# A change to a kernel

A Trainium2 kernel in Tile. Each change is traced through the code before it is run; then its result is given, and at the end why.

## The inputs

From the reference program:

~~~python
D_MODEL = 1024
BATCH = 1
SEQ = 512
DEPTH = 1
CTX_LEN = 256
GRID_W = 64
EPS = 1e-6
N_MOD = 9
D_FF = 2816
M_HEADS = 4
M_HD = 128
M_W = M_HEADS * M_HD
CONV_W = 3
CHUNK = 128
POOL_WINDOWS = (2, 4, 8, 16)
POOL_GROUPS = len(POOL_WINDOWS)
POOL_W = 512
POOL_GW = POOL_W // POOL_GROUPS
MIX_W = M_W + POOL_W
M_COLS = 3 * M_W + 4 * M_HEADS
IN_COLS = M_COLS + POOL_W
kernel_name = 'hybrid_mlstm_pool_macaron_dit'
_drawn_inputs = setup_inputs
def setup_inputs(seed: int = 0) -> dict:
    key = jax.random.key(seed)
    ks = jax.random.split(key, 24)
    nrm = lambda k, shape, s: jax.random.normal(k, shape, jnp.float32) * s
    f_base = jnp.linspace(3.0, 6.0, M_HEADS, dtype=jnp.float32)
    return {
        'x': nrm(ks[0], (BATCH, SEQ, D_MODEL), 1.0),
        'c': nrm(ks[1], (BATCH, D_MODEL), 1.0),
        'ctx': nrm(ks[2], (BATCH, CTX_LEN, D_MODEL), 1.0),
        'c_ctx': nrm(ks[3], (D_MODEL,), 1.0),
        'w_mod': nrm(ks[4], (DEPTH, D_MODEL, N_MOD * D_MODEL), D_MODEL ** -0.5),
        'b_mod': nrm(ks[5], (DEPTH, N_MOD * D_MODEL), 0.02),
        'norm_pre': 1.0 + nrm(ks[6], (DEPTH, 3, D_MODEL), 0.05),
        'norm_post': 1.0 + nrm(ks[7], (DEPTH, 3, D_MODEL), 0.05),
        'ffn_w_in': nrm(ks[8], (DEPTH, 2, D_MODEL, 2 * D_FF), D_MODEL ** -0.5),
        'ffn_w_out': nrm(ks[9], (DEPTH, 2, D_FF, D_MODEL), D_FF ** -0.5),
        'w_in': nrm(ks[10], (DEPTH, D_MODEL, IN_COLS), D_MODEL ** -0.5),
        'w_out': nrm(ks[11], (DEPTH, MIX_W, D_MODEL), MIX_W ** -0.5),
        'conv_w': nrm(ks[12], (DEPTH, CONV_W, M_W), CONV_W ** -0.5),
        'conv_b': nrm(ks[13], (DEPTH, M_W), 0.02),
        'w_q': nrm(ks[14], (DEPTH, M_HEADS, M_HD, M_HD), M_HD ** -0.5),
        'w_k': nrm(ks[15], (DEPTH, M_HEADS, M_HD, M_HD), M_HD ** -0.5),
        'i_bias': nrm(ks[16], (DEPTH, 2, M_HEADS), 0.1),
        'f_bias': f_base + nrm(ks[17], (DEPTH, 2, M_HEADS), 0.1),
        'head_norm': 1.0 + nrm(ks[18], (DEPTH, M_W), 0.05),
        'pool_w': nrm(ks[19], (DEPTH, POOL_GROUPS, POOL_GW, POOL_GW), POOL_GW ** -0.5),
        'pool_scale': 1.0 + nrm(ks[20], (DEPTH, POOL_W), 0.1),
    }
def setup_inputs(seed=0):
    import zlib
    import numpy as np
    out = dict(_drawn_inputs(seed))
    spreads = {}
    factors = {'conv_b': 4.894, 'i_bias': 8.0, 'head_norm': 4.97}
    for name, (base, spread) in spreads.items():
        noise = np.random.default_rng([zlib.crc32(name.encode()), seed]).standard_normal(out[name].shape)
        drawn = base * np.exp(spread * noise) if base else spread * noise
        out[name] = __import__('jax').numpy.asarray(drawn.astype(out[name].dtype))
    for name, factor in factors.items():
        out[name] = (out[name] * factor).astype(out[name].dtype)
    return out
~~~

## The kernel

This version passes the check below. Parts that the changes do not touch are left out, as marked.

~~~python
from contextlib import ExitStack
import concourse.bass as bass
import concourse.tile as tile
from concourse import mybir
from concourse._compat import with_exitstack
from concourse.masks import make_identity
F32 = mybir.dt.float32
F32R = mybir.dt.float32r
BF16 = mybir.dt.bfloat16
AF = mybir.ActivationFunctionType
ALU = mybir.AluOpType
PSUM = bass.MemoryType.PSUM
DRAM = bass.MemoryType.DRAM
P = 128
D = 1024
KD = D // P
DFF = 2816
NF = DFF // P
NCTX = 256
NLAT = 512
NT = NCTX + NLAT
NTT = NT // P
NH = 4
M_W = 512
GCOL = 3 * M_W
PCOL = GCOL + 16
EPS = 1e-6
# ... lines 28 to 33 stand in the diff
               pool_scale, pool_inv, out, dbg=None):
    nc = tc.nc
    V, S, G, T = nc.vector, nc.scalar, nc.gpsimd, nc.tensor
    load = nc.sync.dma_start
    dbg = dbg or {}
    const = ctx.enter_context(tc.tile_pool(name="const", bufs=1))
    ypool = ctx.enter_context(tc.tile_pool(name="ypool", bufs=1))
    wpool = ctx.enter_context(tc.tile_pool(name="wpool", bufs=8))
    rpool = ctx.enter_context(tc.tile_pool(name="rpool", bufs=4))
    spool = ctx.enter_context(tc.tile_pool(name="spool", bufs=8))
    dpool = ctx.enter_context(tc.tile_pool(name="dpool", bufs=1, space=DRAM))
    ps_a = ctx.enter_context(tc.tile_pool(name="ps_a", bufs=4, space=PSUM))
    ps_z = ctx.enter_context(tc.tile_pool(name="ps_z", bufs=2, space=PSUM))
    ps_t = ctx.enter_context(tc.tile_pool(name="ps_t", bufs=2, space=PSUM))
    def pa():
        return ps_a.tile([P, 512], F32, tag="a", name="pa")
    def pz():
        return ps_z.tile([P, 512], F32, tag="z", name="pz")
    def pt():
        return ps_t.tile([P, 512], F32, tag="t", name="pt")
    def raw():
        return rpool.tile([P, D], F32, tag="raw", name="raw")
    def small(n=8):
        return spool.tile([P, 8], F32, tag="sm", name="sm")[:, 0:n]
    def sub_to(eng, out_ap, a, b):
        eng.tensor_tensor(out=out_ap, in0=a, in1=b, op=ALU.subtract)
    def split_w(src, pool=wpool, tag="win", lo_eng=V):
        hi = pool.tile([P, D], F32R, tag=tag, name=tag + "h")
        lo = pool.tile([P, D], F32R, tag=tag, name=tag + "l")
        S.copy(hi, src)
        sub_to(lo_eng, lo, src, hi.bitcast(F32))
        return hi, lo
    def mm3(out_ap, wh, wl, xh, xl, first, last):
        T.matmul(out_ap, lhsT=wh, rhs=xh, start=first, stop=False)
        T.matmul(out_ap, lhsT=wl, rhs=xh, start=False, stop=False)
        T.matmul(out_ap, lhsT=wh, rhs=xl, start=False, stop=last)
# ... lines 70 to 73 left out
    def kc(t, n=P):
        return t.rearrange("p (k c) -> p k c", c=n)
    ident = const.tile([P, P], F32, name="ident")
    make_identity(nc, ident)
    ones_r = const.tile([P, P], F32R, name="ones_r")
    ones = const.tile([P, P], F32, name="ones")
# ... lines 80 to 95 left out
    T.transpose(out=ppc[:, 0:64], in_=prow, identity=ident[0:64, 0:64])
    pcol = const.tile([P, 64], F32, name="pcol")
    V.tensor_copy(pcol, ppc[:, 0:64])
    sc = const.tile([P, 16], F32, name="sc")
    S.activation(out=sc, in_=pcol[:, 0:16], func=AF.Silu)
# ... lines 101 to 104 left out
    def power(ms, n):
        r = small(n)
        G.tensor_tensor(out=r, in0=ms, in1=mhalf[:, 0:n], op=ALU.pow)
        return r
    def square_to(ssq, src, junk):
        S.activation(out=junk, in_=src, func=AF.Square, scale=D ** -0.5, accum_out=ssq)
    def rstd1(src, junk):
        ms = small(1)
        square_to(ms, src, junk)
        m2 = small(1)
        G.tensor_scalar(out=m2, in0=ms, scalar1=EPS, scalar2=None, op0=ALU.add)
        return power(m2, 1)
    def rstd2(halves):
        m2 = small(1)
        G.tensor_scalar(out=m2, in0=halves[:, 0:1], scalar1=halves[:, 1:2], scalar2=EPS, op0=ALU.add, op1=ALU.add)
        return power(m2, 1)
    yh = ypool.tile([P, KD, NT], F32R, name="yh")
    yl = ypool.tile([P, KD, NT], F32R, name="yl")
# ... lines 123 to 129 stand in the diff
                cs = slice(h * 512, (h + 1) * 512)
                V.scalar_tensor_tensor(out=z[:, cs], in0=z[:, cs], scalar=r, in1=gc[:, cs], op0=ALU.mult, op1=ALU.mult)
                V.tensor_add(z[:, cs], z[:, cs], xr[:, cs])
                load(store[:, cs], z[:, cs])
            return
        V.scalar_tensor_tensor(out=z, in0=z, scalar=r, in1=gc, op0=ALU.mult, op1=ALU.mult)
        V.tensor_add(z, z, xr)
        if store is not None:
            load(store, z)
        r2 = rstd1(z, junk)
# ... lines 140 to 157 stand in the diff
        load(tl, rows[key].broadcast_to([P, D]))
        return tl
    def columns(name, keys):
        n = len(keys)
        crow = spool.tile([32, P], F32, tag="crow", name="crow", bufs=1)
        for i, key in enumerate(keys):
            load(crow[8 * i:8 * i + 8, :], rows[key].rearrange("o (k p) -> (o k) p", p=P))
        p = pt()
        T.transpose(out=p[:, 0:8 * n], in_=crow[0:8 * n, :], identity=ident[0:8 * n, 0:8 * n])
# ... lines 167 to 169 left out
    class Ffn:
        def __init__(self, wi, wo_ap, tiles, c_lo, c_hi, pool, done, filler, junk):
            self.wi, self.wo_ap, self.tiles, self.c_lo, self.pool = wi, wo_ap, tiles, c_lo, pool
            self.done, self.filler, self.junk = done, filler, junk
            self.ncol = c_hi - c_lo
            self.g, self.w = {}, {}
# ... lines 176 to 193 left out
        def block(self, f, c0, n):
            qs = (pa(), pa())
            for i in range(2):
                wh, wl = self.w[f][i]
# ... lines 198 to 206 left out
        def out_g(self, fs, first, last):
            ws = []
# ... lines 209 to 213 left out
            for i, t in enumerate(self.tiles):
                halves = small(2)
                for h in range(2):
                    q = pz()
                    cols = slice(h * 512, (h + 1) * 512)
                    for j, f in enumerate(fs):
                        gh, gl = self.g[f]
                        wh, wl = ws[j]
# ... lines 222 to 231 left out
        def run(self, blocks_of, started=()):
            groups = [list(range(2 * i, min(NF, 2 * i + 2))) for i in range((NF + 1) // 2)]
            for i, gr in enumerate(groups):
# ... lines 235 to 237 left out
                if i == 0:
                    self.z = self.pool.tile([P, len(self.tiles), D], F32, tag="z", name="z", bufs=1)
                else:
                    self.out_g(groups[i - 1], i == 1, False)
            self.out_g(groups[-1], False, True)
    with ExitStack() as sx:
        pool = sx.enter_context(tc.tile_pool(name="ffn1", bufs=6))
        def m4(dt=F32):
            return pool.tile([P, D], dt, tag="m4", name="m4")
        junk = pool.tile([P, D], BF16, name="junk", bufs=1)
        chain = {}
        def done1(t, z, halves):
# ... lines 250 to 274 stand in the diff
            for ty in range(2):
# ... lines 276 to 282 stand in the diff
                        o = pr[0:4, ty * 256:(ty + 1) * 256]
                        T.matmul(o, lhsT=sc4[:, k], rhs=kc(wh, 256)[:, j], start=(k == 0), stop=False)
                        T.matmul(o, lhsT=sc4[:, k], rhs=kc(wl, 256)[:, j], start=False, stop=(k == KD - 1))
                S.copy(rowt[:, ty * 256:(ty + 1) * 256], pr[0:4, ty * 256:(ty + 1) * 256])
            pc = pt()
            for j in range(4):
                T.matmul(pc[:, 2 * j:2 * j + 2], lhsT=rowt[:, j * P:(j + 1) * P], rhs=sel4, start=True, stop=True)
            pcv = pc[:, 0:8].rearrange("p (t k s) -> p t k s", t=2, k=2)
            ks = slice(2 * q, 2 * q + 2)
            bview = pcol[:, 16:32].rearrange("p (t k) -> p t k", t=2)
            for ty in range(2):
                V.tensor_tensor(out=ab[:, ty, ks, :], in0=pcv[:, ty],
                                in1=bview[:, ty, ks].rearrange("p (k o) -> p k o", o=1).broadcast_to([P, 2, 2]),
                                op=ALU.add)
# ... lines 297 to 307 stand in the diff
                f1.weights(q)
            for f, (c0, n), qs in early:
                if q >= f:
                    f1.accumulate(f, c0, n, qs, range(0, 2 * q + 2) if q == f else range(2 * q, 2 * q + 2))
        for f, (c0, n), qs in early:
            f1.gate(f, c0, n, qs)
        f1.block(1, *blocks1[1])
        def mod_steps():
            for blk, streams in ((2, (0, 1)), (3, (0, 1)), (4, (0, 1)), (5, (0,)), (6, (0,)), (7, (0,)), (8, (0,))):
                accs = {}
                for st in streams:
# ... lines 319 to 329 left out
                for st in streams:
# ... lines 331 to 336 left out
                    for h in range(2):
                        cols = slice(h * 512, (h + 1) * 512)
# ... lines 339 to 341 left out
                        if ty == 0:
                            S.copy(res[:, cols], p)
                        elif ty == 1:
                            V.scalar_tensor_tensor(out=res[:, cols], in0=p, scalar=1.0, in1=gb[:, cols],
                                                   op0=ALU.add, op1=ALU.mult)
                        else:
                            V.scalar_tensor_tensor(out=res[:, cols], in0=p, scalar=(1.0 if j == 1 else 0.5),
                                                   in1=gb[:, cols], op0=ALU.mult, op1=ALU.mult)
                    row = dpool.tile([1, D], F32, name=f"row{blk}_{st}")
                    rows[(blk, st)] = row
                    load(row, res[0:1, :])
# ... lines 353 to 360 stand in the diff
            chain["g"] = [bc_row(m4(), (2, st)) for st in range(2)]
            cols = columns("ycol1", [(4, 0), (3, 0), (4, 1), (3, 1)])
            chain["y"] = [(cols[0], cols[1]), (cols[2], cols[3])]
        f1.run(lambda f: blocks1, started=(0, 1))
    if "y1" in dbg:
        load(dbg["y1"], yh.bitcast(F32))
    with ExitStack() as sx:
        pool = sx.enter_context(tc.tile_pool(name="mix", bufs=1))
        def h4(dt=F32):
            return pool.tile([P, D], dt, tag="h4", name="h4", bufs=HB)
        vx = pool.tile([P, NTT, NH, P + 1], F32, name="vx")
        V.memset(vx[:, :, :, P:P + 1], 1.0)
        wv = []
        for q in range(4):
            r = raw()
            load(kc(r, 512), w_in[q * 256:(q + 1) * 256, M_W:2 * M_W].rearrange("(k p) c -> p k c", p=P))
            wh, wl = split_w(r)
            wv += [(kc(wh, 512)[:, j], kc(wl, 512)[:, j]) for j in range(2)]
        for t in range(NTT):
            q = pa()
            ts = slice(t * P, (t + 1) * P)
# ... lines 382 to 387 stand in the diff
        gb = const.tile([P, 1], F32, name="gb")
        V.memset(gb, 0.0)
        for j in range(4):
            cs = GCOL + 4 * j
            load(rgv[:, :, 32 * j:32 * j + 4], w_in[:, cs:cs + 4].rearrange("(k p) c -> p k c", p=P))
            src = i_bias if j < 2 else f_bias
            load(gb[32 * j:32 * j + 4, :], src[j % 2:j % 2 + 1, :].rearrange("d h -> h d"))
        wh, wl = split_w(rg)
        wh, wl = kc(wh), kc(wl)
        R = 64
        ir, fr, tr, rst, br, dr, mu = (h4() for _ in range(7))
        for c0, n in ((0, 384), (384, 384)):
# ... lines 400 to 407 left out
        V.scalar_tensor_tensor(out=t_, in0=f_, scalar=-1.0, in1=f_, op0=ALU.mult, op1=ALU.max)
        S.activation(out=t_, in_=t_, func=AF.Exp, scale=-1.0)
        S.activation(out=t_, in_=t_, func=AF.Ln, bias=ones[0:R, 0:1], scale=1.0)
        V.scalar_tensor_tensor(out=f_, in0=f_, scalar=0.0, in1=t_, op0=ALU.min, op1=ALU.subtract)
# ... lines 412 to 418 left out
        V.tensor_tensor_scan(out=br[lo, 0:NT], data0=rst[lo, 0:NT], data1=fr[lo, 0:NT], initial=0.0,
                             op0=ALU.mult, op1=ALU.add)
        V.tensor_tensor_scan(out=br[hi, 0:NT][:, ::-1], data0=rst[hi, 0:NT][:, ::-1], data1=fr[hi, 0:NT][:, ::-1],
                             initial=0.0, op0=ALU.mult, op1=ALU.add)
# ... lines 423 to 427 left out
        V.tensor_tensor_scan(out=mu[lo, 0:NT], data0=dr[lo, 0:NT], data1=ir[lo, 0:NT], initial=0.0,
                             op0=ALU.add, op1=ALU.max)
        V.tensor_tensor_scan(out=mu[hi, 0:NCTX][:, ::-1], data0=dr[hi, 0:NCTX][:, ::-1], data1=ir[hi, 0:NCTX][:, ::-1],
                             initial=0.0, op0=ALU.add, op1=ALU.max)
        V.tensor_tensor_scan(out=mu[hi, NCTX:NT][:, ::-1], data0=dr[hi, NCTX:NT][:, ::-1],
                             data1=ir[hi, NCTX:NT][:, ::-1], initial=mu[hi, 0:1], op0=ALU.add, op1=ALU.max)
        mc = const.tile([R, 18], F32, name="mc")
# ... lines 435 to 441 left out
        V.tensor_copy(mcv[hi, 12:18], ch(mu, 32, R)[:, :, 0:1])
        V.tensor_sub(mc[:, 6:12], mc[:, 0:6], mc[:, 12:18])
        S.activation(out=mc[:, 6:12], in_=mc[:, 6:12], func=AF.Exp)
        V.tensor_sub(ch(tr), ch(ir), mcv[:, 12:18].broadcast_to([R, 6, P]))
        S.activation(out=t_, in_=t_, func=AF.Exp)
        V.tensor_copy(tr[R:2 * R, 0:NT], i_)
        LA = slice(NCTX, NT)
        V.tensor_add(br[0:R, LA], br[0:R, LA], mu[0:R, LA])
        S.activation(out=br[0:R, LA], in_=br[0:R, LA], func=AF.Exp, scale=-1.0)
        negmu = pool.tile([R, 2, NLAT], F32R, name="negmu")
# ... lines 452 to 484 stand in the diff
                        channel_multiplier=-1)
        G.affine_select(out=masks[:, 1], in_=masks[:, 1], pattern=[[-1, P]], compare_op=ALU.is_ge, fill=0.0, base=0,
                        channel_multiplier=1)
        wqk = pool.tile([P, 2, NH, P], F32, name="wqk")
        load(wqk[:, 0], w_q.rearrange("h d e -> d h e"))
# ... lines 490 to 495 stand in the diff
            S.copy(m[:, 0:512], src)
            V.tensor_sub(m[:, 512:1024], src, m[:, 0:512].bitcast(F32))
            mix[k] = m
# ... lines 499 to 522 stand in the diff
                l, r = (1, 0) if lv == 2 else (lv // 4, lv // 4)
                if lv == win:
                    m = 0
                    o = h4().rearrange("p (r c) -> p r c", c=GW)
                    G.memset(o[:, 0:4], 0.0)
                    G.memset(o[:, 12:16], 0.0)
                    dst = o[:, 4:12, :]
                else:
                    m = (win - lv) // 2
                    o = h4()[:, 0:GROWS * PW].rearrange("p (r c) -> p r c", c=PW)
                    dst = o[:, :, 8 - m:8 + GW + m]
# ... lines 534 to 536 left out
            if win <= GROWS:
                lv = 2
                while lv <= win:
                    l, r = (1, 0) if lv == 2 else (lv // 4, lv // 4)
                    m = (win - lv) // 2
                    o = h4().rearrange("p (r c) -> p r c", c=GW)
                    padd(o[:, 4 - m:12 + m], src[:, 4 - m - l:12 + m - l], src[:, 4 - m + r:12 + m + r])
                    src = o
                    lv *= 2
                tot = src[:, 4:12]
            else:
                o = h4().rearrange("p (r c) -> p r c", c=GW)
                padd(o[:, 0:4], src[:, 4:8], src[:, 8:12])
                padd(o[:, 4:6], o[:, 0:2], o[:, 2:4])
                padd(o[:, 6:7], o[:, 4:5], o[:, 5:6])
# ... lines 552 to 573 stand in the diff
            S.activation(out=u0, in_=up[:, 0:770], func=AF.Identity, scale=pcol[:, 40 + h:41 + h],
                         bias=pcol[:, 52 + h:53 + h])
            for j in (1, 2):
# ... lines 577 to 640 stand in the diff
                    cs = slice(j * P, (j + 1) * P)
                    V.tensor_scalar(out=ex[:, cs], in0=q[:, cs], scalar1=tcol[:, 2 + j, 1, d, h:h + 1], scalar2=0.0,
# ... lines 643 to 744 stand in the diff
        gc2 = pool.tile([P, D], F32, name="gc2", bufs=1)
        bc_row(gc2, (8, 0))
# ... lines 747 to 753 stand in the diff
        'conv_w', 'conv_b', 'w_q', 'w_k', 'i_bias', 'f_bias', 'head_norm', 'pool_w', 'pool_scale']
_SHAPES = {
    'x': (NLAT, D), 'c': (KD, P), 'ctx': (NCTX, D), 'c_ctx': (KD, P), 'w_mod': (D, 9 * D), 'b_mod': (9, D),
    'norm_pre': (3, D), 'norm_post': (3, D), 'ffn_w_in': (2, D, 2 * DFF), 'ffn_w_out': (2, DFF, D),
    'w_in': (D, PCOL + 512), 'w_out': (D, D), 'conv_w': (12, P), 'conv_b': (4, P), 'w_q': (4, P, P),
    'w_k': (4, P, P), 'i_bias': (2, 4), 'f_bias': (2, 4), 'head_norm': (4, P), 'pool_w': (4, P, P),
    'pool_scale': (4, P),
# ... lines 761 to 768 left out
def kernel(**inputs):
# ... lines 770 to 775 left out
    arrays, args = {}, []
    def give(name, a):
        arrays[f"in_{name}_dram"] = a
        args.append(nc.dram_tensor(f"in_{name}_dram", a.shape, _mybir.dt.from_np(a.dtype), kind="ExternalInput").ap())
# ... lines 780 to 782 left out
    args.append(nc.dram_tensor("out_0_dram", (1, NLAT, D), F32, kind="ExternalOutput").ap())
# ... lines 784 to 787 left out
~~~

## The check

Each version is built for the chip and then run in the instruction-level simulator with its race detector on. The run must end, and the outputs must be finite and agree with the reference within bounds. A version can fail by a data race, a semaphore race, a deadlock, NaN or inf, wrong values, a read of memory that it has not written, or a refusal by the build. The simulator fills memory that was never written with NaN and refuses most reads of bytes that still belong to an earlier tile. Tile gives a tile its slot at its first write; tiles of one tag take their slots in the order in which the code first writes them, while other ready work may be reordered; a deadlock over slots is found when the kernel is built.

## Change 1, to the kernel above

~~~diff
--- before.py
+++ after.py
@@ -28,6 +28,7 @@
 WINDOWS = (2, 4, 8, 16)
 GROWS, GW = 8, 64
 HB = 16
+F = (3.5, 4.0, 4.0, 3.0, 3.5)
 @with_exitstack
 def tile_layer(ctx: ExitStack, tc: tile.TileContext, x, c, ctxt, c_ctx, w_mod, b_mod, norm_pre, norm_post,
                ffn_w_in, ffn_w_out, w_in, w_out, conv_w, conv_b, w_q, w_k, i_bias, f_bias, head_norm, pool_w,
@@ -123,7 +124,7 @@
     rows = {}
     x1_d = [dpool.tile([P, D], F32, name=f"x1_{t}") for t in range(4)]
     x2_d = [dpool.tile([P, D], F32, name=f"x2_{t}") for t in range(4)]
-    def ada_tile(t, z, halves, xr, gc, store, nxt, junk):
+    def ada_tile(t, z, halves, xr, gc, store, nxt, junk, half):
         r = rstd2(halves)
         if nxt is None:
             for h in range(2):
@@ -140,18 +141,18 @@
         V.tensor_scalar_mul(xr, z, r2)
         scale, shift = nxt
         ts = slice(t * P, (t + 1) * P)
-        yf = z if store is None else raw()
         for q in range(2):
+            yf = half()
             p = pt()
             for j in range(4):
                 k = 4 * q + j
                 T.transpose(out=p[:, j * P:(j + 1) * P], in_=xr[:, k * P:(k + 1) * P], identity=ident)
             for j in range(4):
                 k = 4 * q + j
-                S.activation(out=yf[:, k * P:(k + 1) * P], in_=p[:, j * P:(j + 1) * P], func=AF.Identity,
+                S.activation(out=yf[:, j * P:(j + 1) * P], in_=p[:, j * P:(j + 1) * P], func=AF.Identity,
                              scale=scale[:, k:k + 1], bias=shift[:, k:k + 1])
             ks = slice(4 * q, 4 * q + 4)
-            ysrc = kc(yf[:, q * 512:(q + 1) * 512])
+            ysrc = kc(yf)
             S.copy(yh[:, ks, ts], ysrc)
             V.tensor_sub(yl[:, ks, ts], ysrc, yh[:, ks, ts].bitcast(F32))
     def bc_row(tl, key):
@@ -250,25 +251,30 @@
             if not chain:
                 begin_chain()
             st = 1 if t < 2 else 0
-            xr = raw()
+            xr = m4()
             load(xr, ctxt[t * P:(t + 1) * P, :] if t < 2 else x[(t - 2) * P:(t - 1) * P, :])
-            ada_tile(t, z, halves, xr, chain["g"][st], None if t < 2 else x1_d[t - 2], chain["y"][st], junk)
+            ada_tile(t, z, halves, xr, chain["g"][st], None if t < 2 else x1_d[t - 2], chain["y"][st], junk,
+                     lambda: pool.tile([P, 512], F32, tag="s", name="yf", bufs=2))
         blocks1 = ((0, 384), (384, 384))
         f1 = Ffn(ffn_w_in[0], ffn_w_out[0], range(NTT), 0, NT, pool, done1, lambda: filler(), junk)
-        xnT = pool.tile([P, KD, NT], F32, tag="z", name="xnT", bufs=1)
-        for t in range(NTT):
-            xt = m4()
-            load(xt, ctxt[t * P:(t + 1) * P, :] if t < 2 else x[(t - 2) * P:(t - 1) * P, :])
-            r = rstd1(xt, junk)
-            V.tensor_scalar_mul(xt, xt, r)
-            for q in range(2):
-                p = pt()
-                for j in range(4):
-                    k = 4 * q + j
-                    T.transpose(out=p[:, j * P:(j + 1) * P], in_=xt[:, k * P:(k + 1) * P], identity=ident)
-                S.copy(xnT[:, 4 * q:4 * q + 4, t * P:(t + 1) * P], kc(p))
+        def normalise():
+            xnT = pool.tile([P, KD, NT], F32, tag="z", name="xnT", bufs=1)
+            for t in range(NTT):
+                xt = m4()
+                load(xt, ctxt[t * P:(t + 1) * P, :] if t < 2 else x[(t - 2) * P:(t - 1) * P, :])
+                r = rstd1(xt, junk)
+                V.tensor_scalar_mul(xt, xt, r)
+                for q in range(2):
+                    p = pt()
+                    for j in range(4):
+                        k = 4 * q + j
+                        T.transpose(out=p[:, j * P:(j + 1) * P], in_=xt[:, k * P:(k + 1) * P], identity=ident)
+                    S.copy(xnT[:, 4 * q:4 * q + 4, t * P:(t + 1) * P], kc(p))
+            return xnT
         ab = const.tile([P, 2, KD, 2], F32, name="ab")
         early = [(0, blocks1[0], (pa(), pa())), (0, blocks1[1], (pa(), pa())), (1, blocks1[0], (pz(), pz()))]
+        def mod_load(r, cs, kh):
+            return load(kc(r, 256), w_mod[kh * 512:(kh + 1) * 512, cs:cs + 256].rearrange("(k p) c -> p k c", p=P))
         for q in range(4):
             pr = pt()
             rowt = spool.tile([4, 512], F32, tag="rowt", name="rowt", bufs=2)
@@ -276,7 +282,7 @@
                 for kh in range(2):
                     r = raw()
                     cs = ty * D + q * 256
-                    load(kc(r, 256), w_mod[kh * 512:(kh + 1) * 512, cs:cs + 256].rearrange("(k p) c -> p k c", p=P))
+                    last_load = mod_load(r, cs, kh)
                     wh, wl = split_w(r, pool=pool, tag="wo")
                     for j in range(4):
                         k = kh * 4 + j
@@ -297,11 +303,13 @@
             V.scalar_tensor_tensor(out=ab[:, 1, ks, :], in0=ab[:, 1, ks, :], scalar=1.0,
                                    in1=pcol[:, 32 + 2 * q:34 + 2 * q].rearrange("p (k o) -> p k o", o=1).broadcast_to([P, 2, 2]),
                                    op0=ALU.add, op1=ALU.mult)
+            if q == 0:
+                xnT = normalise()
             for k in range(2 * q, 2 * q + 2):
                 for st, c0, n in ((1, 0, NCTX), (0, NCTX, NLAT)):
                     v = xnT[:, k, c0:c0 + n]
-                    V.tensor_scalar(out=v, in0=v, scalar1=ab[:, 1, k, st:st + 1], scalar2=ab[:, 0, k, st:st + 1],
-                                    op0=ALU.mult, op1=ALU.add)
+                    S.activation(out=v, in_=v, func=AF.Identity, scale=ab[:, 1, k, st:st + 1],
+                                 bias=ab[:, 0, k, st:st + 1])
                 S.copy(yh[:, k], xnT[:, k])
                 sub_to(V, yl[:, k], xnT[:, k], yh[:, k].bitcast(F32))
             if q < 2:
@@ -353,8 +361,9 @@
                     yield
         steps = mod_steps()
         def filler():
-            for _ in range(4):
-                next(steps, None)
+            with tc.issue_after(last_load.ins):
+                for _ in range(4):
+                    next(steps, None)
         def begin_chain():
             for _ in steps:
                 pass
@@ -382,6 +391,14 @@
             for k in range(KD):
                 mm3(q, yh[:, k, ts], yl[:, k, ts], wv[k][0], wv[k][1], k == 0, k == KD - 1)
             S.copy(vx[:, t, :, 0:P], kc(q))
+        def mm(*args, **kw):
+            return tc.keep_in_program_order(T.matmul(*args, **kw))
+        def tp(**kw):
+            return tc.keep_in_program_order(T.transpose(**kw))
+        def mm3p(out_ap, wh, wl, xh, xl, first, last):
+            mm(out_ap, lhsT=wh, rhs=xh, start=first, stop=False)
+            mm(out_ap, lhsT=wl, rhs=xh, start=False, stop=False)
+            mm(out_ap, lhsT=wh, rhs=xl, start=False, stop=last)
         rg = raw()
         rgv = kc(rg)
         G.memset(rg, 0.0)
@@ -452,33 +469,6 @@
         V.tensor_scalar_mul(mu[0:R, LA], mu[0:R, LA], -1.0)
         S.copy(negmu[:, 0], mu[0:R, LA])
         V.tensor_sub(negmu[:, 1], mu[0:R, LA], negmu[:, 0].bitcast(F32))
-        tcol = pool.tile([P, 6, 2, 2, 4], F32, name="tcol")
-        for half in range(2):
-            p = pt()
-            for j in range(3):
-                T.transpose(out=p[:, j * P:(j + 1) * P], in_=tr[:, (3 * half + j) * P:(3 * half + j + 1) * P],
-                            identity=ident)
-            for a in range(2):
-                V.tensor_copy(tcol[:, 3 * half:3 * half + 3, a],
-                              p[:, 0:384].rearrange("p (c a d r) -> p c a d r", c=3, a=2, d=2)[:, :, a, :, 0:4])
-        gcol = pool.tile([P, 4, 2, 4], F32, name="gcol")
-        p = pt()
-        for j in range(4):
-            T.transpose(out=p[:, j * R:(j + 1) * R], in_=br[0:R, NCTX + j * P:NCTX + (j + 1) * P],
-                        identity=ident[0:R, 0:R])
-        V.tensor_copy(gcol, p[:, 0:4 * R].rearrange("p (c d r) -> p c d r", c=4, d=2)[:, :, :, 0:4])
-        selm = ident[0:R, 0:R].rearrange("p (d r) -> p d r", d=2)[:, :, 0:4]
-        sel = pool.tile([R, 8], F32R, name="sel")
-        bd = pool.tile([R, 8, 12], F32, name="bd")
-        for d in range(2):
-            V.tensor_copy(sel[:, 4 * d:4 * d + 4], selm[:, d])
-            V.tensor_tensor(out=bd[:, 4 * d:4 * d + 4],
-                            in0=selm[:, d].rearrange("p (r o) -> p r o", o=1).broadcast_to([R, 4, 12]),
-                            in1=mc[:, 0:12].rearrange("p (o a) -> p o a", o=1).broadcast_to([R, 4, 12]), op=ALU.mult)
-        p = pt()
-        T.matmul(p[:, 0:96], lhsT=ones[0:R, :], rhs=bd.rearrange("p a b -> p (a b)"), start=True, stop=True)
-        cs_b = pool.tile([P, 8, 12], F32, name="cs_b")
-        V.tensor_copy(cs_b.rearrange("p a b -> p (a b)"), p[:, 0:96])
         masks = pool.tile([P, 2, P], F32, name="masks")
         G.memset(masks, 1.0)
         G.affine_select(out=masks[:, 0], in_=masks[:, 0], pattern=[[1, P]], compare_op=ALU.is_ge, fill=0.0, base=0,
@@ -490,6 +480,34 @@
         load(wqk[:, 1], w_k.rearrange("h d e -> d h e"))
         wp = pool.tile([P, NH, P], F32, name="wp")
         load(wp, pool_w.rearrange("g d e -> d g e"))
+        tcol = pool.tile([P, 6, 2, 2, 4], F32, name="tcol")
+        gcol = pool.tile([P, 4, 2, 4], F32, name="gcol")
+        sel = pool.tile([R, 8], F32R, name="sel")
+        bd = pool.tile([R, 8, 12], F32, name="bd")
+        cs_b = pool.tile([P, 8, 12], F32, name="cs_b")
+        def rows_to_columns():
+            for half in range(2):
+                p = pt()
+                for j in range(3):
+                    tp(out=p[:, j * P:(j + 1) * P], in_=tr[:, (3 * half + j) * P:(3 * half + j + 1) * P],
+                                identity=ident)
+                for a in range(2):
+                    V.tensor_copy(tcol[:, 3 * half:3 * half + 3, a],
+                                  p[:, 0:384].rearrange("p (c a d r) -> p c a d r", c=3, a=2, d=2)[:, :, a, :, 0:4])
+            p = pt()
+            for j in range(4):
+                tp(out=p[:, j * R:(j + 1) * R], in_=br[0:R, NCTX + j * P:NCTX + (j + 1) * P],
+                            identity=ident[0:R, 0:R])
+            V.tensor_copy(gcol, p[:, 0:4 * R].rearrange("p (c d r) -> p c d r", c=4, d=2)[:, :, :, 0:4])
+            selm = ident[0:R, 0:R].rearrange("p (d r) -> p d r", d=2)[:, :, 0:4]
+            for d in range(2):
+                V.tensor_copy(sel[:, 4 * d:4 * d + 4], selm[:, d])
+                V.tensor_tensor(out=bd[:, 4 * d:4 * d + 4],
+                                in0=selm[:, d].rearrange("p (r o) -> p r o", o=1).broadcast_to([R, 4, 12]),
+                                in1=mc[:, 0:12].rearrange("p (o a) -> p o a", o=1).broadcast_to([R, 4, 12]), op=ALU.mult)
+            p = pt()
+            mm(p[:, 0:96], lhsT=ones[0:R, :], rhs=bd.rearrange("p a b -> p (a b)"), start=True, stop=True)
+            V.tensor_copy(cs_b.rearrange("p a b -> p (a b)"), p[:, 0:96])
         mix = {}
         def to_mix(k, src):
             m = h4(F32R)
@@ -499,24 +517,26 @@
         def project(q, wts, c0, n):
             wh, wl = wts
             for k in range(KD):
-                mm3(q[:, 0:n], wh[:, k], wl[:, k], yh[:, k, c0:c0 + n], yl[:, k, c0:c0 + n], k == 0, k == KD - 1)
-        def cols(c0):
+                mm3p(q[:, 0:n], wh[:, k], wl[:, k], yh[:, k, c0:c0 + n], yl[:, k, c0:c0 + n], k == 0, k == KD - 1)
+                yield n * 1.275e-3
+        def wcols(c0):
             wh, wl = split_w(load_cols(w_in, c0))
             return kc(wh), kc(wl)
         PW = GW + 16
+        idhs, ups, uas, ogs = {}, {}, {}, {}
+        def padd(o, a, b):
+            G.tensor_tensor(out=o, in0=a, in1=b, op=ALU.add)
         def pool_front(g):
             win = WINDOWS[g]
-            wts = cols(PCOL + g * P)
-            q = pa()
-            project(q, wts, NCTX, NLAT)
+            wts = wcols(PCOL + g * P)
             A = h4()[:, 0:GROWS * PW].rearrange("p (r c) -> p r c", c=PW)
             G.memset(A, 0.0)
-            S.copy(A[:, :, 8:8 + GW], kc(q, GW))
             idh = h4()
             inv, dh = kc(idh[:, 0:512], GW), kc(idh[:, 512:1024], GW)
             load(idh[:, 0:512], pool_inv[g:g + 1, :].broadcast_to([P, NLAT]))
-            def padd(o, a, b):
-                G.tensor_tensor(out=o, in0=a, in1=b, op=ALU.add)
+            q = pa()
+            yield from project(q, wts, NCTX, NLAT)
+            S.copy(A[:, :, 8:8 + GW], kc(q, GW))
             src = A
             lv = 2
             while lv <= win:
@@ -552,22 +572,23 @@
                 tot = o[:, 6:7, :].broadcast_to([P, GROWS, GW])
             G.tensor_tensor(out=inv, in0=tot, in1=inv, op=ALU.mult)
             G.tensor_tensor(out=dh, in0=inv, in1=A[:, :, 8:8 + GW], op=ALU.subtract)
-            return idh
-        def pool_back(g, idh):
+            idhs[g] = idh
+        def pool_back(g):
+            idh = idhs.pop(g)
             q = pz()
-            T.matmul(q, lhsT=wp[:, g], rhs=idh[:, 512:1024], start=True, stop=True)
+            mm(q, lhsT=wp[:, g], rhs=idh[:, 512:1024], start=True, stop=True)
             mf = idh[:, 0:512]
             S.activation(out=mf, in_=q, func=AF.Identity, scale=pcol[:, 60 + g:61 + g])
             to_mix(NH + g, mf)
         DKS = float(P) ** -0.5
-        def head_front(h):
-            wts = cols(h * P)
+        def head_u(h):
+            wts = wcols(h * P)
             up = h4()
             for c0, c1 in ((0, 1), (257, 259), (771, 772)):
                 V.memset(up[:, c0:c1], 0.0)
             for c0, n, o in ((0, NCTX, 1), (NCTX, NLAT, 259)):
                 q = pa()
-                project(q, wts, c0, n)
+                yield from project(q, wts, c0, n)
                 S.copy(up[:, o:o + n], q[:, 0:n])
             ua = h4()
             u0 = ua[:, 0:770]
@@ -577,64 +598,83 @@
                 V.scalar_tensor_tensor(out=u0, in0=up[:, j:j + 770], scalar=pcol[:, 40 + 4 * j + h:41 + 4 * j + h],
                                        in1=u0, op0=ALU.mult, op1=ALU.add)
             S.activation(out=u0, in_=u0, func=AF.Silu)
-            uc = [ua[:, t * P:(t + 1) * P] for t in range(2)] + [ua[:, 258 + t * P:258 + (t + 1) * P] for t in range(4)]
-            ul = ua[:, 258:770]
-            qk = h4()
-            qT, kT = qk[:, 0:512], qk[:, 512:1024]
+            uas[h] = ua
+        def out_gate(h):
+            wts = wcols(2 * M_W + h * P)
             q = pa()
-            T.matmul(q, lhsT=wqk[:, 0, h], rhs=ul, start=True, stop=True)
-            S.copy(qT, q)
-            q = pa()
-            T.matmul(q, lhsT=wqk[:, 1, h], rhs=ul, start=True, stop=True)
-            S.mul(kT, q, DKS)
-            kn = pool.tile([P, 6, P], F32, tag="kn", name="kn", bufs=2)
-            for half in range(2):
-                q = pa()
-                for j in range(3):
-                    T.matmul(q[:, j * P:(j + 1) * P], lhsT=uc[3 * half + j], rhs=wqk[:, 1, h], start=True, stop=True)
-                S.mul(kn[:, 3 * half:3 * half + 3], kc(q[:, 0:384]), DKS)
-            sm = h4()
-            q = pa()
-            for j in range(4):
-                T.matmul(q[:, j * P:(j + 1) * P], lhsT=kT[:, j * P:(j + 1) * P], rhs=qT[:, j * P:(j + 1) * P],
-                         start=True, stop=True)
-            for d in range(2):
-                V.tensor_tensor(out=kc(sm[:, d * 512:(d + 1) * 512]), in0=kc(q),
-                                in1=masks[:, d].rearrange("p (o t) -> p o t", o=1).broadcast_to([P, 4, P]),
-                                op=ALU.mult)
-            return qT, kn, sm
-        def out_gate(h):
-            wts = cols(2 * M_W + h * P)
-            q = pa()
-            project(q, wts, NCTX, NLAT)
+            yield from project(q, wts, NCTX, NLAT)
             og = pool.tile([P, 512], F32, tag="og", name="og", bufs=2)
             S.activation(out=og, in_=q, func=AF.Tanh, scale=0.5)
             V.tensor_scalar(out=og, in0=og, scalar1=0.5, scalar2=0.5, op0=ALU.mult, op1=ALU.add)
-            return og
-        def core(h, fr_):
-            qT, kn, sm = fr_
-            hm = h4()
-            hs = hm[:, 0:512]
-            for d in range(2):
-                dh = 4 * d + h
-                sd = sm[:, d * 512:(d + 1) * 512]
-                order = (0, 1, 2, 3, 4, 5) if d == 0 else (1, 0, 5, 4, 3, 2)
+            ogs[h] = og
+        queue = []
+        def fill(us):
+            while us > 0 and queue:
+                c = next(queue[0], None)
+                if c is None:
+                    queue.pop(0)
+                elif c == 0:
+                    return
+                else:
+                    us -= c
+        class Head:
+            def __init__(self, h):
+                self.h = h
+                self.st, self.qw = {}, {}
+            def queries(self):
+                h = self.h
+                ua = uas.pop(h)
+                uc = [ua[:, o:o + P] for o in (0, P, 258, 258 + P, 258 + 2 * P, 258 + 3 * P)]
+                ul = ua[:, 258:770]
+                qk = h4()
+                self.qT, self.kT = qk[:, 0:512], qk[:, 512:1024]
+                q = pz()
+                mm(q, lhsT=wqk[:, 0, h], rhs=ul, start=True, stop=True)
+                S.copy(self.qT, q)
+                q = pz()
+                mm(q, lhsT=wqk[:, 1, h], rhs=ul, start=True, stop=True)
+                S.mul(self.kT, q, DKS)
+                self.kn = pool.tile([P, 6, P], F32, tag="kn", name="kn", bufs=2)
+                for half in range(2):
+                    q = pt()
+                    for j in range(3):
+                        mm(q[:, j * P:(j + 1) * P], lhsT=uc[3 * half + j], rhs=wqk[:, 1, h], start=True, stop=True)
+                    S.mul(self.kn[:, 3 * half:3 * half + 3], kc(q[:, 0:384]), DKS)
+            def scores(self):
+                sm = h4()
+                q = pz()
+                for j in range(4):
+                    cs = slice(j * P, (j + 1) * P)
+                    mm(q[:, cs], lhsT=self.kT[:, cs], rhs=self.qT[:, cs], start=True, stop=True)
+                self.sd = [sm[:, d * 512:(d + 1) * 512] for d in range(2)]
+                for d in range(2):
+                    V.tensor_tensor(out=kc(self.sd[d]), in0=kc(q),
+                                    in1=masks[:, d].rearrange("p (o t) -> p o t", o=1).broadcast_to([P, 4, P]),
+                                    op=ALU.mult)
+                self.hm = h4()
+            def states(self, d):
+                h, dh = self.h, 4 * d + self.h
+                order = (0, 1, 2, 3, 4) if d == 0 else (1, 0, 5, 4, 3)
                 wk = h4()[:, 0:6 * P]
-                V.tensor_tensor(out=kc(wk), in0=kn, in1=tcol[:, :, 0, d, h:h + 1].broadcast_to([P, 6, P]), op=ALU.mult)
+                V.tensor_tensor(out=kc(wk), in0=self.kn, in1=tcol[:, :, 0, d, h:h + 1].broadcast_to([P, 6, P]),
+                                op=ALU.mult)
                 kv = [pt(), pt()]
+                parts = [kv[ci // 3][:, (ci % 3) * (P + 1):(ci % 3 + 1) * (P + 1)] for ci in range(5)]
                 for ci in range(5):
-                    o = kv[ci // 3][:, (ci % 3) * (P + 1):(ci % 3 + 1) * (P + 1)]
-                    T.matmul(o, lhsT=kc(wk)[:, order[ci]], rhs=vx[:, order[ci], h], start=True, stop=True)
+                    mm(parts[ci], lhsT=kc(wk)[:, order[ci]], rhs=vx[:, order[ci], h], start=True, stop=True)
                 st = pool.tile([P, 5, P + 1], F32, tag="st", name="st", bufs=2)
-                S.copy(st[:, 0], kv[0][:, 0:P + 1])
+                S.copy(st[:, 0], parts[0])
                 for ci in range(1, 5):
-                    o = kv[ci // 3][:, (ci % 3) * (P + 1):(ci % 3 + 1) * (P + 1)]
                     V.scalar_tensor_tensor(out=st[:, ci], in0=st[:, ci - 1],
-                                           scalar=cs_b[:, dh, 6 + order[ci]:7 + order[ci]], in1=o,
+                                           scalar=cs_b[:, dh, 6 + order[ci]:7 + order[ci]], in1=parts[ci],
                                            op0=ALU.mult, op1=ALU.add)
+                self.st[d] = st
+            def decays(self, d):
+                h, dh = self.h, 4 * d + self.h
                 q = pz()
-                T.matmul(q, lhsT=sel[:, dh:dh + 1].broadcast_to([R, P]), rhs=negmu[:, 0], start=True, stop=False)
-                T.matmul(q, lhsT=sel[:, dh:dh + 1].broadcast_to([R, P]), rhs=negmu[:, 1], start=False, stop=True)
+                lhs = sel[:, dh:dh + 1].broadcast_to([R, P])
+                mm(q, lhsT=lhs, rhs=negmu[:, 0], start=True, stop=False)
+                mm(q, lhsT=lhs, rhs=negmu[:, 1], start=False, stop=True)
                 eq = h4()
                 ex, qw = eq[:, 0:512], eq[:, 512:1024]
                 for j in range(4):
@@ -643,102 +683,129 @@
                                     op0=ALU.add, op1=ALU.min)
                     S.activation(out=qw[:, cs], in_=q[:, cs], func=AF.Exp, bias=cs_b[:, dh, 2 + j:3 + j], scale=1.0)
                 S.activation(out=ex, in_=ex, func=AF.Exp)
-                V.tensor_mul(sd, sd, ex)
-                V.tensor_mul(qw, qw, qT)
+                V.tensor_mul(self.sd[d], self.sd[d], ex)
+                V.tensor_mul(qw, qw, self.qT)
+                self.qw[d] = qw
+            def outputs(self, d):
+                h = self.h
+                hs, sd, qw, st = self.hm[:, 0:512], self.sd[d], self.qw[d], self.st[d]
                 dn = small(4)
-                for js, nn in ((range(0, 3), 3), (range(3, 4), 1)):
+                for j0, nn in ((0, 3), (3, 1)):
                     q = pt()
-                    j0 = js[0]
-                    for i, jj in enumerate(js):
-                        j = jj if d == 0 else 3 - jj
+                    for i in range(nn):
+                        j = j0 + i if d == 0 else 3 - j0 - i
                         cs = slice(j * P, (j + 1) * P)
                         o = q[:, i * (P + 1):(i + 1) * (P + 1)]
-                        T.matmul(o, lhsT=sd[:, cs], rhs=vx[:, 2 + j, h], start=True, stop=False)
-                        T.matmul(o, lhsT=qw[:, cs], rhs=st[:, 1 + jj], start=False, stop=True)
+                        mm(o, lhsT=sd[:, cs], rhs=vx[:, 2 + j, h], start=True, stop=False)
+                        mm(o, lhsT=qw[:, cs], rhs=st[:, 1 + j0 + i], start=False, stop=True)
                     den = q[:, 0:nn * (P + 1)].rearrange("p (c e) -> p c e", e=P + 1)[:, :, P:P + 1]
-                    gs = gcol[:, j0:j0 + nn, d, h:h + 1] if d == 0 else gcol[:, ::-1][:, j0:j0 + nn, d, h:h + 1]
+                    gs = (gcol if d == 0 else gcol[:, ::-1])[:, j0:j0 + nn, d, h:h + 1]
                     dv = dn[:, j0:j0 + nn].rearrange("p (c e) -> p c e", e=1)
                     V.scalar_tensor_tensor(out=dv, in0=den, scalar=-1.0, in1=gs, op0=ALU.mult, op1=ALU.max)
                     V.tensor_tensor(out=dv, in0=dv, in1=den, op=ALU.max)
                     V.reciprocal(dv, dv)
-                    for i, jj in enumerate(js):
-                        j = jj if d == 0 else 3 - jj
+                    for i in range(nn):
+                        j = j0 + i if d == 0 else 3 - j0 - i
                         cs = slice(j * P, (j + 1) * P)
                         o = q[:, i * (P + 1):i * (P + 1) + P]
                         if d == 0:
-                            S.mul(hs[:, cs], o, dn[:, jj:jj + 1])
+                            S.mul(hs[:, cs], o, dn[:, j0 + i:j0 + i + 1])
                         else:
-                            V.scalar_tensor_tensor(out=hs[:, cs], in0=o, scalar=dn[:, jj:jj + 1], in1=hs[:, cs],
-                                                   op0=ALU.mult, op1=ALU.add)
-            return hm
-        def head_back(h, hm, og):
-            hs, mf = hm[:, 0:512], hm[:, 512:1024]
-            ssq = small(4)
-            for j in range(4):
-                cs = slice(j * P, (j + 1) * P)
-                S.activation(out=mf[:, cs], in_=hs[:, cs], func=AF.Square, accum_out=ssq[:, j:j + 1])
-            ms = small(4)
-            G.tensor_scalar(out=ms, in0=ssq, scalar1=1.0 / P, scalar2=EPS, op0=ALU.mult, op1=ALU.add)
-            r = power(ms, 4)
-            V.tensor_tensor(out=kc(hs), in0=kc(hs), in1=r.rearrange("p (c e) -> p c e", e=1).broadcast_to([P, 4, P]),
-                            op=ALU.mult)
-            q = pz()
-            for j in range(4):
-                cs = slice(j * P, (j + 1) * P)
-                T.transpose(out=q[:, cs], in_=hs[:, cs], identity=ident)
-            V.scalar_tensor_tensor(out=mf, in0=q, scalar=pcol[:, 56 + h:57 + h], in1=og, op0=ALU.mult, op1=ALU.mult)
-            to_mix(h, mf)
-        order_g = (3, 2, 1, 0)
-        fr_q = [head_front(0)]
-        pd = {order_g[0]: pool_front(order_g[0])}
-        for h in range(NH):
-            if h + 1 < NH:
-                fr_q.append(head_front(h + 1))
-            hm = core(h, fr_q.pop(0))
-            og = out_gate(h)
-            if h + 1 < NH:
-                pd[order_g[h + 1]] = pool_front(order_g[h + 1])
-            head_back(h, hm, og)
-            pool_back(order_g[h], pd.pop(order_g[h]))
+                            V.scalar_tensor_tensor(out=hs[:, cs], in0=o, scalar=dn[:, j0 + i:j0 + i + 1],
+                                                   in1=hs[:, cs], op0=ALU.mult, op1=ALU.add)
+            def norm(self):
+                hs, mf = self.hm[:, 0:512], self.hm[:, 512:1024]
+                ssq = small(4)
+                for j in range(4):
+                    cs = slice(j * P, (j + 1) * P)
+                    S.activation(out=mf[:, cs], in_=hs[:, cs], func=AF.Square, accum_out=ssq[:, j:j + 1])
+                ms = small(4)
+                G.tensor_scalar(out=ms, in0=ssq, scalar1=1.0 / P, scalar2=EPS, op0=ALU.mult, op1=ALU.add)
+                r = power(ms, 4)
+                V.tensor_tensor(out=kc(hs), in0=kc(hs),
+                                in1=r.rearrange("p (c e) -> p c e", e=1).broadcast_to([P, 4, P]), op=ALU.mult)
+            def back(self):
+                h, hs, mf = self.h, self.hm[:, 0:512], self.hm[:, 512:1024]
+                q = pz()
+                for j in range(4):
+                    cs = slice(j * P, (j + 1) * P)
+                    tp(out=q[:, cs], in_=hs[:, cs], identity=ident)
+                V.scalar_tensor_tensor(out=mf, in0=q, scalar=pcol[:, 56 + h:57 + h], in1=ogs.pop(h),
+                                       op0=ALU.mult, op1=ALU.mult)
+                to_mix(h, mf)
+        wsh, qs0 = {}, []
+        def wout_weights(half, ks):
+            cols = slice(half * 512, (half + 1) * 512)
+            r = raw()
+            for j, k in enumerate(ks):
+                load(r[:, j * 512:(j + 1) * 512], w_out[k * P:(k + 1) * P, cols])
+            wh, wl = split_w(r)
+            for j, k in enumerate(ks):
+                wsh[(half, k)] = (kc(wh, 512)[:, j], kc(wl, 512)[:, j])
+        def zmm(q, t, k, half, first, last):
+            m = mix[k]
+            (mm3 if half else mm3p)(q, m[:, t * P:(t + 1) * P], m[:, 512 + t * P:512 + (t + 1) * P], *wsh[(half, k)], first, last)
+        KORDER = (7, 6, 0, 5, 1, 2, 4, 3)
+        def out_half0():
+            for i, k in enumerate(KORDER[:-1]):
+                if i % 2 == 0:
+                    wout_weights(0, KORDER[i:i + 2])
+                if not qs0:
+                    qs0.extend(pa() for _ in range(4))
+                while k not in mix:
+                    yield 0
+                for t in range(4):
+                    zmm(qs0[t], t, k, 0, i == 0, False)
+                    yield 0.65
+        ALL = 1e9
+        heads = [Head(h) for h in range(NH)]
+        queue += [head_u(0), pool_front(3), head_u(1)]
+        fill(ALL)
+        heads[0].queries()
+        queue += [out_gate(0), pool_front(2), head_u(2), out_gate(1), pool_front(1), head_u(3), out_gate(2), pool_front(0),
+                  out_gate(3), out_half0()]
+        rows_to_columns()
+        for h, hd in enumerate(heads):
+            if h:
+                hd.queries()
+                heads[h - 1].back()
+            fill(F[0])
+            hd.states(0)
+            hd.scores()
+            hd.decays(0)
+            hd.decays(1)
+            fill(F[1])
+            hd.states(1)
+            fill(F[2])
+            hd.outputs(0)
+            pool_back(3 - h)
+            fill(F[3])
+            hd.outputs(1)
+            hd.norm()
+            fill(F[4] if h < 3 else 9.0)
+        heads[3].back()
+        fill(ALL)
         junk = pool.tile([P, D], BF16, tag="kn", name="junk2", bufs=2)
         zt = [h4() for _ in range(4)]
         gc = bc_row(h4(), (5, 0))
         ycol2 = columns("ycol2", [(7, 0), (6, 0)])
         halves = [small(2) for _ in range(4)]
-        korder = (7, 6, 0, 5, 1, 4, 2, 3)
         for half in range(2):
             cols = slice(half * 512, (half + 1) * 512)
-            ws = {}
-            for a in range(0, 8, 2):
-                r = raw()
-                for j in range(2):
-                    k = korder[a + j]
-                    load(r[:, j * 512:(j + 1) * 512], w_out[k * P:(k + 1) * P, cols])
-                wh, wl = split_w(r)
-                for j in range(2):
-                    ws[korder[a + j]] = (kc(wh, 512)[:, j], kc(wl, 512)[:, j])
-            def zmm(q, t, k):
-                m = mix[k]
-                mm3(q, m[:, t * P:(t + 1) * P], m[:, 512 + t * P:512 + (t + 1) * P], ws[k][0], ws[k][1],
-                    k == korder[0], k == korder[-1])
-            if half == 0:
-                qs = [pa() for _ in range(4)]
-                for k in korder:
-                    for t in range(4):
-                        zmm(qs[t], t, k)
-                for t in range(4):
-                    V.tensor_copy(zt[t][:, cols], qs[t])
-                    square_to(halves[t][:, 0:1], zt[t][:, cols], junk[:, cols])
-            else:
-                for t in range(4):
-                    q = pa()
-                    for k in korder:
-                        zmm(q, t, k)
-                    V.tensor_copy(zt[t][:, cols], q)
-                    square_to(halves[t][:, 1:2], zt[t][:, cols], junk[:, cols])
+            if half:
+                for i in range(0, 8, 2):
+                    wout_weights(1, KORDER[i:i + 2])
+            for t in range(4):
+                q = pa() if half else qs0[t]
+                for k in (KORDER if half else KORDER[-1:]):
+                    zmm(q, t, k, half, half == 1 and k == KORDER[0], k == KORDER[-1])
+                V.tensor_copy(zt[t][:, cols], q)
+                square_to(halves[t][:, half:half + 1], zt[t][:, cols], junk[:, cols])
+                if half:
                     xr = raw()
                     load(xr, x1_d[t])
-                    ada_tile(t + 2, zt[t], halves[t], xr, gc, x2_d[t], ycol2, junk)
+                    ada_tile(t + 2, zt[t], halves[t], xr, gc, x2_d[t], ycol2, junk,
+                             lambda: pool.tile([P, 512], F32, tag="og", name="yf", bufs=2))
     with ExitStack() as sx:
         pool = sx.enter_context(tc.tile_pool(name="ffn2", bufs=6))
         junk = pool.tile([P, D], BF16, name="junk3", bufs=1)
@@ -747,7 +814,7 @@
         def done2(t, z, halves):
             xr = raw()
             load(xr, x2_d[t - 2])
-            ada_tile(t, z, halves, xr, gc2, out[(t - 2) * P:(t - 1) * P, :], None, junk)
+            ada_tile(t, z, halves, xr, gc2, out[(t - 2) * P:(t - 1) * P, :], None, junk, None)
         f2 = Ffn(ffn_w_in[1], ffn_w_out[1], range(2, NTT), NCTX, NT, pool, done2, lambda: None, junk)
         f2.run(lambda f: ((NCTX, 256), (NCTX + 256, 256)) if f < 2 else ((NCTX, NLAT),))
 _INS = ['x', 'c', 'ctx', 'c_ctx', 'w_mod', 'b_mod', 'norm_pre', 'norm_post', 'ffn_w_in', 'ffn_w_out', 'w_in', 'w_out',
~~~

### Trace

1. The hunks in order.
 - A constant `F`.
 - `ada_tile` takes `half` and writes yf as two [P,512] tiles.
 - ffn1: xr moves from `raw()` to `m4()`, with tag "s" for yf; `normalise()` is deferred to q == 0; `mod_load` and `last_load` are new; V.tensor_scalar becomes S.activation.
 - `filler` runs inside `tc.issue_after`.
 - `mm`, `tp`, `mm3p` wrap TensorE instructions.
 - `rows_to_columns` is moved later.
 - `project`, `pool_front`, `head_u`, `out_gate` become generators on `queue`; class `Head` replaces head_front, core and head_back.
 - `out_half0` holds four `pa` banks in `qs0`.
 - The tail uses tag "og" for yf, and `done2` passes None.

2. `ada_tile`. For q=1, j=0..3 the activation writes yf columns j*128 up to 512 from p at the same j, with k=4..7 only in scale and shift. `kc(yf)` is [P,4,128], matching `yh[:, 4:8, ts]`. All 512 columns are written before the copy. With `nxt` None the function returns before `half()`, so None is never called.

3. Does xr in `m4` run out of six slots? In done1, `chain["g"]` keeps two and each xr dies inside its own call, so two of them overlapping makes four. The users in the left-out lines of `mod_steps` precede, since `begin_chain` exhausts `steps`. Tag "s" costs at most 2 × 2 KiB; whether it already exists, and the pool total, cannot be formed from the printed lines.

4. `normalise`. xnT is first written at q=0, before `v = xnT[:, k, ...]`. The pt tiles pr and pc are read out (`S.copy(rowt...)`, the ab adds) before the twelve p tiles, so two banks suffice. The six early tiles are four in pa and two in pz, so none of them occupies pt. xnT's tag "z" with one slot is followed by self.z in `f1.run`, after the last xnT read at q=3.

5. The activation has [P,1] pointer scale and bias and runs in place on one access pattern. The Trainium skill gives ACTIVATE as func(scale*in + bias) with per-partition pointer operands, so it equals the old mult and add.

6. `issue_after(last_load.ins)`. Could an edge point forward in a cycle? `filler` is defined after the q loop, and `last_load` then names the q=3, ty=1, kh=1 load. Later sync loads wait behind an earlier one. That load needs only a raw slot held by earlier code, so no cycle forms.

7. Do the generators deliver before use? A 512-column project step costs 0.6528, a 256-column one 0.3264. The first `fill(ALL)` finishes head_u(0), pool_front(3), head_u(1).
 - h=0, fills 3.5, 4, 4, 3, 3.5: og0 six steps; og0 two and pool_front(2) five; pool_front(2) three and head_u(2) seven small; one small and five large; three large and og1 three. So ogs[0], idhs[2], uas[2] exist.
 - h=1: og1 five and pool_front(1) one; pool_front(1) seven; it ends, then head_u(3) eight small and three large; five large; it ends, then og2 six. ogs[1], idhs[1] exist. uas[3] is set when the fifth fill resumes the generator.
 - h=2: og2 two and pool_front(0) four; pool_front(0) four and og3 three; og3 five and two steps of out_half0; the rest goes to out_half0. ogs[2], idhs[0], ogs[3] exist before h=3.
 No pop misses its key. At h=0, `pool_back(3)` has idhs[3].

8. `out_half0` order (7,6,0,5,1,2,4). At h=2's third fill mix[7] exists, and mix[6] and mix[0] since h=1. mix[5] comes from pool_back(1) at h=2, ahead of the fourth fill. mix[2] comes at the start of h=3. mix[4] needs pool_back(0) at h=3; otherwise `yield 0` makes `fill` return. After `heads[3].back()` all keys exist, so `fill(ALL)` ends.

9. The four qs0 banks stay open. Is a pa tile requested while they are held? The queue is serial and out_half0 is last; the Head methods use only pz and pt. Half 1 takes pa after qs0 is copied out, tile by tile. Flags: i==0 starts each of four separate banks, and the tail's `KORDER[-1:]` stops with k=3. The suspended project groups also own their bank, so no start elsewhere clears their bits; the skill's zero region is one bank by quadrants.

10. h4 with 16 slots, counted in code order because the kept PE order could turn an excess into a deadlock.
 - Initial fill: tr, br, ua0, A, idh3, src, o = 7.
 - h=1, third fill: mix7, mix0, idh2, ua2, sm, eq0, eq1, A, idh1, src, o = 11, 12 with wk.
 - h=2, second fill: four mix, idh1, ua3, sm, eq0, eq1, A, idh0, two o = 13, 14 or 15 if qk2 and wk have not yet drained.
 - Tail: eight mix, four zt, gc = 13.
 hm takes its slot only in `outputs(0)`. Every count fits.

11. Other slots. og has two: og2 is written in h=2's first fill, after `heads[0].back()` in h=1; og3 after `heads[1].back()`. st has two, read by outputs(0) and outputs(1) before the next head's states. kn's last read is states(1). kv fills both pt banks, and its V reads are in the same method. Half 0 of w_out holds eight "win" tiles, the pool's eight, with no wcols left; half 1's eight follow the last half-0 use. Each wait is on earlier code, so program order does not close a cycle.

12. `rows_to_columns` runs after queries(0) and before states(0). tcol, gcol, sel, cs_b are written there and first read in states, decays and outputs. tr and br stay live until it reads them. queries(0) reads wqk, whose loads are above.

13. Head arithmetic. parts[3] and parts[4] are kv[1] columns 0:129 and 129:258. For d=1, j0=3, i=0 gives j=0, dn column 3 and st index 4, with gcol reversed at 3 being chunk 0, consistent. hs is written for all j by d=0 before d=1 adds. The kv matmuls each start in a shared bank but none accumulates, and each pair in outputs is issued together, in kept order.

14. Tail. yf on tag "og" has [P,512] F32, the old shape, and all ogs are popped. xr stays raw, one per t. junk2 fits in a kn slot (2048 of 3072 bytes). halves hold four of eight small tiles.

15. No fault was found. The riskiest new access is the four held `pa` banks under program-ordered matmuls, closed by out_half0 being last in `queue` and `while k not in mix: yield 0`. The residue is the unseen ffn1 space and the builder's handling of the two tc calls. The forecast is that the version passes.

Verdict before the run: it passes the check (chance of passing: 80 in 100).

### Result

The version passed the check.

## Why change 1 passed

A near version deadlocked:

~~~text
DeadlockException: Deadlock detected!
Tile winh_6908 (needed by I-6910, InstTensorCopy from kernel.py::64) is waiting for a slot of tag 'win' of pool 'wpool' (bufs=8); all of that tag's slots are held by winh_6619, winh_6677, winh_6762, winh_6901, winl_6620, winl_6678, winl_6763, winl_6902.
Tile pa_6639 (needed by I-6640, InstMatmult from kernel.py::395) is waiting for a slot of tag 'a' of pool 'ps_a' (bufs=4); all of that tag's slots are held by pa_6530, pa_6531, pa_6532, pa_6533.
[cut]
~~~

From that version to this one:

~~~diff
--- before.py
+++ after.py
@@ -629,13 +629,13 @@
                 qk = h4()
                 self.qT, self.kT = qk[:, 0:512], qk[:, 512:1024]
-                q = pa()
+                q = pz()
                 mm(q, lhsT=wqk[:, 0, h], rhs=ul, start=True, stop=True)
                 S.copy(self.qT, q)
-                q = pa()
+                q = pz()
                 mm(q, lhsT=wqk[:, 1, h], rhs=ul, start=True, stop=True)
                 S.mul(self.kT, q, DKS)
                 self.kn = pool.tile([P, 6, P], F32, tag="kn", name="kn", bufs=2)
                 for half in range(2):
-                    q = pa()
+                    q = pt()
                     for j in range(3):
                         mm(q[:, j * P:(j + 1) * P], lhsT=uc[3 * half + j], rhs=wqk[:, 1, h], start=True, stop=True)
~~~

The place most easily broken is PSUM tag "a", which has four slots. `qs0.extend(pa() for _ in range(4))` asks for all four in h=2's third fill; that fill's two steps first write two of them and the fourth fill the other two, so from then on all four slots are held. They are released only by `V.tensor_copy(zt[t][:, cols], q)` in the tail, after the k=3 matmuls. Those need mix[3], which `heads[3].back()` makes, and that needs `heads[3].queries()`, which comes after the four were taken. So no Head method from then on may ask for a pa tile. In this version `queries` takes `q = pz()` twice and `q = pt()` per half, and the remaining Head methods and `pool_back` use only pz and pt.

The near version kept `pa()` in exactly those three lines. Its message shows pa_6639, needed by the matmul I-6640, waiting while consecutive pa_6530 to pa_6533 hold the tag: likely the first query matmul of head 3 against `qs0`. The cycle follows from the code; that the build stops on it comes from the message. The full 'win' tag is likely a consequence: half-0 weights cannot drain, and a later `wout_weights` pair waits.

On a chip. No chip run of this version is shown, and a pass in the simulator leaves that open.

The trace in hindsight. The forecast was right, and step 9 decided it: "the Head methods use only pz and pt" is the fact that differs from the near version. Step 15 is false where it says the held banks are "closed by out_half0 being last in `queue` and `while k not in mix: yield 0`": the near version has both lines and deadlocked; the pz and pt tiles in `queries` close it. The fill counts of step 7, recounted, hold: out_half0 gets two steps in h=2's third fill, then five and six, so the banks are held before `heads[3].queries()`.

The pass settles for this build the ffn1 space and the two tc calls, left open in steps 3 and 15. Steps 3 and 10 rest partly on left-out lines or on estimated slot lifetimes.

To carry over. When a change keeps accumulators open in every slot of a PSUM tag across interleaved work, list every later request for that tag up to the release, and check that the release depends on none of them, neither through an operand of the accumulation nor through a kept engine order.
